# A change to a kernel

A Trainium2 kernel in Tile. Each change is traced through the code before it is run; then its result is given, and at the end why.

## The inputs

From the reference program:

~~~python
D_MODEL = 1024
BATCH = 1
SEQ = 1024
DEPTH = 1
N_MIXERS = 2
EPS = 1e-6
GDN_QK_HEADS = 8
GDN_V_HEADS = 16
GDN_HEAD_DIM = 128
GDN_CONV = 4
GDN_CHUNK = 64
GDN_QK_W = GDN_QK_HEADS * GDN_HEAD_DIM
GDN_V_W = GDN_V_HEADS * GDN_HEAD_DIM
GDN_CONV_W = 2 * GDN_QK_W + GDN_V_W
GDN_IN = GDN_CONV_W + GDN_V_W + 2 * GDN_V_HEADS
NSA_HEADS = 16
NSA_GROUPS = 4
NSA_HPG = NSA_HEADS // NSA_GROUPS
NSA_HEAD_DIM = 64
NSA_CMP_LEN = 32
NSA_CMP_STRIDE = 16
NSA_SLC_LEN = 64
NSA_TOP_K = 8
NSA_WINDOW = 512
NSA_QBLOCK = 128
NSA_Q_W = NSA_HEADS * NSA_HEAD_DIM
NSA_KV_W = NSA_GROUPS * NSA_HEAD_DIM
NSA_IN = 2 * NSA_Q_W + 6 * NSA_KV_W + 3 * NSA_HEADS
REL_BUCKETS = 32
REL_MAX_DIST = 128
NEG_INF = -1e30
kernel_name = 'hybrid_gdn_nsa_adaln'
_drawn_inputs = setup_inputs
def setup_inputs(seed: int = 0) -> dict:
    key = jax.random.key(seed)
    ks = jax.random.split(key, 20)
    n_a = (DEPTH + N_MIXERS - 1) // N_MIXERS
    n_b = DEPTH // N_MIXERS
    nrm = lambda k, shape, scale: jax.random.normal(k, shape, jnp.float32) * scale
    dt = jnp.exp(jax.random.uniform(ks[7], (n_a, GDN_V_HEADS), jnp.float32, math.log(1e-3), math.log(1e-1)))
    return {
        'x': nrm(ks[0], (BATCH, SEQ, D_MODEL), 1.0),
        'c': nrm(ks[1], (BATCH, D_MODEL), 1.0),
        'ada_w': nrm(ks[2], (DEPTH, D_MODEL, 3 * D_MODEL), D_MODEL ** -0.5),
        'ada_b': nrm(ks[3], (DEPTH, 3 * D_MODEL), 0.01),
        'norm_g': 1.0 + nrm(ks[4], (DEPTH, D_MODEL), 0.05),
        'gdn_w_in': nrm(ks[5], (n_a, D_MODEL, GDN_IN), D_MODEL ** -0.5),
        'gdn_conv_w': nrm(ks[6], (n_a, GDN_CONV, GDN_CONV_W), GDN_CONV ** -0.5),
        'gdn_a_log': jnp.log(jax.random.uniform(ks[8], (n_a, GDN_V_HEADS), jnp.float32, 1.0, 16.0)),
        'gdn_dt_bias': dt + jnp.log(-jnp.expm1(-dt)),
        'gdn_norm_w': 1.0 + nrm(ks[9], (n_a, GDN_HEAD_DIM), 0.05),
        'gdn_w_out': nrm(ks[10], (n_a, GDN_V_W, D_MODEL), GDN_V_W ** -0.5),
        'nsa_w_in': nrm(ks[11], (n_b, D_MODEL, NSA_IN), D_MODEL ** -0.5),
        'nsa_cmp_pos': nrm(ks[12], (n_b, 2, NSA_CMP_LEN, NSA_HEAD_DIM), 0.1),
        'nsa_cmp_w1': nrm(ks[13], (n_b, 2, NSA_CMP_LEN * NSA_HEAD_DIM, NSA_HEAD_DIM), (NSA_CMP_LEN * NSA_HEAD_DIM) ** -0.5),
        'nsa_cmp_w2': nrm(ks[14], (n_b, 2, NSA_HEAD_DIM, NSA_HEAD_DIM), NSA_HEAD_DIM ** -0.5),
        'nsa_w_out': nrm(ks[15], (n_b, NSA_Q_W, D_MODEL), NSA_Q_W ** -0.5),
        'rel_bias': nrm(ks[16], (REL_BUCKETS, NSA_HEADS), 0.5),
        'final_g': 1.0 + nrm(ks[17], (D_MODEL,), 0.05),
    }
def setup_inputs(seed=0):
    import zlib
    import numpy as np
    out = dict(_drawn_inputs(seed))
    spreads = {}
    factors = {'ada_b': 5.087}
    for name, (base, spread) in spreads.items():
        noise = np.random.default_rng([zlib.crc32(name.encode()), seed]).standard_normal(out[name].shape)
        drawn = base * np.exp(spread * noise) if base else spread * noise
        out[name] = jnp.asarray(drawn.astype(out[name].dtype))
    for name, factor in factors.items():
        out[name] = (out[name] * factor).astype(out[name].dtype)
    return out
~~~

## The kernel

This version passes the check below. Parts that the changes do not touch are left out, as marked.

~~~python
import itertools
from contextlib import ExitStack
import concourse.bass as bass
import concourse.tile as tile
from concourse import mybir
from concourse._compat import with_exitstack
from concourse.masks import make_identity
F32 = mybir.dt.float32
F32R = mybir.dt.float32r
BF16 = mybir.dt.bfloat16
AF = mybir.ActivationFunctionType
ALU = mybir.AluOpType
PSUM = bass.MemoryType.PSUM
DRAM = bass.MemoryType.DRAM
P = 128
EPS = 1e-6
NEG = -1e30
XB, WB = 8, 3
WA0 = 7
EV_ACT = (0, 1, 3, 5)
KV = (0, 0, 6, 6, 6, 6, 6, 7)
# ... lines 22 to 28 stand in the diff
NE = 15
# ... lines 30 to 44 stand in the diff
            if a.end is None:
                return None
            t = max(t, a.end + (LATS if a.eng == self.eng else LAT))
# ... lines 48 to 59 stand in the diff
        return op
    def mark(self):
        op = Op()
        op.end = self.now
        return op
    def hold(self, tag, readers):
        ops = []
        self.held.setdefault(tag, []).append((ops, readers))
        return ops
    def avail(self, tag, bufs):
        left = [(o, n) for o, n in self.held.get(tag, []) if len(o) < n or any(not self.done(a) for a in o)]
        self.held[tag] = left
        return len(left) < bufs
    def done(self, *ops):
        return all(o is None or (o.end is not None and o.end + LATP <= self.now) for o in ops)
    def advance(self, upto):
        while True:
            best = None
            for eng, q in self.queue.items():
                if not q:
                    continue
                free = self.free.get(eng, 0)
                ready = [(max(t, free), op) for op in q[:80] if (t := op.start()) is not None]
# ... lines 83 to 86 left out
                if best is None or t < best[0]:
                    best = (t, eng, op)
            if best is None or best[0] > upto:
                return
            t, eng, op = best
            self.queue[eng].remove(op)
            op.fn()
            if op.table and op.table != self.table:
                t, self.table = t + TABLE, op.table
            op.end = t + op.cost
# ... lines 97 to 103 left out
def gdn_layer(ctx: ExitStack, tc: tile.TileContext, x, c, ada_w, ada_b, norm_g, w_in, conv_w, a_log, dt_bias,
              norm_w, w_out, final_g, out):
    nc = tc.nc
    B, T, D = x.shape
    KT = D // P
    NT = T // P
    HQ = 8
    HV = 16
    NTAP = conv_w.shape[1]
    TH = 512
    NHALF = T // TH
    NCT = 32
    Z0 = NCT * P
# ... lines 117 to 120 left out
    const = ctx.enter_context(tc.tile_pool(name="const", bufs=1))
    wpool = ctx.enter_context(tc.tile_pool(name="wpool", bufs=2))
# ... lines 123 to 133 left out
    nc.gpsimd.affine_select(triu, ones, pattern=[[1, P]], compare_op=ALU.is_ge, fill=0.0, base=0,
                            channel_multiplier=-1)
    mask = const.tile([P, P], F32, name="mask")
# ... lines 137 to 142 left out
    GS = [P, NT, HV]
    beta = const.tile(GS, F32, name="beta")
    ngc = const.tile(GS, F32, name="ngc")
# ... lines 146 to 153 left out
    def h_part(hf, part, dtype=F32R):
        name = f"h{hf}{part}"
        return hpool.tile([P, 4, TH], dtype, name=name, tag=name, bufs=1)
# ... lines 157 to 159 left out
        nc.gpsimd.tensor_tensor(lo, raw, hi.bitcast(F32), op=ALU.subtract)
    wv = w_in.rearrange("(k p) n -> p k n", p=P)
    ahead = {}
    def load_w(c0, m, pool, hi_tag="whi", lo_tag="wlo", bufs=2):
        if c0 in ahead:
            return ahead.pop(c0)
        hi = pool.tile([P, KT, P], F32R, name=hi_tag, tag=hi_tag, bufs=bufs)
        lo = pool.tile([P, KT, P], F32R, name=lo_tag, tag=lo_tag, bufs=bufs)
        for k4 in range(0, KT, 4):
            ks = slice(k4, k4 + 4)
            raw = wpool.tile([P, 4, P], F32, name="wraw", tag="wraw", bufs=3)
# ... lines 171 to 173 left out
    def project_k(w, m, half, ps, k):
        hi, lo = w
# ... lines 176 to 182 left out
        return pp.tile(list(shape), F32, name=tag, tag=tag, bufs=nbuf.get(tag, 1))
    p0 = ExitStack()
    q0 = p0.enter_context(tc.tile_pool(name="q0", bufs=1))
    rows = q0.tile([41, P], F32, name="rows")
# ... lines 187 to 235 left out
    def ada_slice(wa, accs, ks=range(KT), k0=0):
# ... lines 237 to 254 left out
    def modulate(i):
# ... lines 256 to 267 left out
        for hf in range(NHALF):
            s = slice(hf * TH, (hf + 1) * TH)
            nc.scalar.activation(xT[:, i, s], xT[:, i, s], AF.Identity, scale=scale_c[:, i:i + 1],
                                 bias=shift_c[:, i:i + 1])
# ... lines 272 to 279 left out
        for hf in range(NHALF):
# ... lines 281 to 285 left out
    def gates(ptb, held):
# ... lines 287 to 292 left out
        V = lambda fn, *after, cost=330: order.put("dve", cost, fn, after, rank=0)
        A = lambda fn, *after: order.put("act", 350, fn, after, table="exp")
        order.put("pool", 300, lambda: nc.gpsimd.tensor_tensor(below, ones, triu, op=ALU.subtract))
        h0 = order.put("act", 300, lambda: nc.scalar.copy(pba, ptb[:, :, 3 * HV:]), holds=held)
        h1 = order.put("act", 300, lambda: nc.scalar.copy(pbb, ptb[:, :, 2 * HV:3 * HV]), holds=held)
        h0 = V(lambda: nc.vector.tensor_tensor(pba, pba, ptb[:, :, HV:2 * HV], op=ALU.add), h0)
# ... lines 299 to 325 left out
        order.gc = order.put("sp", DMA, lambda: nc.sync.dma_start(out=gc_dram.rearrange("h n c -> (h n) c"), in_=grow),
                             (a,))
# ... lines 328 to 332 left out
        order.gate = (d, e, f, b)
# ... lines 334 to 340 left out
    def first_w(j, load=False):
        c0, m = first[j]
        if load:
            raw = q0.tile([P, D], F32, name="w0raw", tag="xt", bufs=XB)[:, :KT * m].rearrange("p (k n) -> p k n", n=m)
# ... lines 345 to 350 left out
    def first_lo(j):
        hi, lo = w0[j][:, :, 0], w0[j][:, :, 1]
        nc.vector.tensor_tensor(lo, raw0[j], hi.bitcast(F32), op=ALU.subtract)
# ... lines 354 to 364 left out
    with tc.manual_schedule(engines={nc.tensor.engine, nc.vector.engine, nc.scalar.engine, nc.gpsimd.engine}):
# ... lines 366 to 400 left out
        for i in range(KT):
# ... lines 402 to 410 left out
            for hf in range(NHALF):
                first_project(i, 2, hf)
            units += [(i, j, hf) for hf in range(NHALF) for j in range(2)]
            if i == 0:
# ... lines 415 to 417 left out
                nc.scalar.activation(nea, nea, AF.Exp)
            if i in PRE:
                c0 = (9, 1)[PRE.index(i)] * P
                ahead[c0] = load_w(c0, P, wpool)
# ... lines 422 to 425 left out
    cp = ctx.enter_context(tc.tile_pool(name="cp", bufs=2))
# ... lines 427 to 431 left out
    order = Order()
    order.table = "exp"
    act, vec, pool = (lambda fn, n, *after, **kw: order.put("act", AC.get(n, n), fn, after, **kw),
                      lambda fn, n, *after, **kw: order.put("dve", VC.get(n, n), fn, after, **kw),
                      lambda fn, n, *after, **kw: order.put("pool", n, fn, after, **kw))
    load = lambda fn, *after, **kw: order.put("sp", DMA, fn, after, **kw)
    done, free = order.done, lambda tag: order.avail(tag, nbuf.get(tag, 1))
    rings = {}
    def ring(tag, bufs):
        r = rings.setdefault(tag, [])
        r.append([])
        return (r[-bufs - 1] if len(r) > bufs else []), r[-1]
# ... lines 444 to 461 stand in the diff
                                                                     op1=ALU.add), 512, *d)]
            mine += d
            self.prev = xb, a
            return act(lambda: nc.scalar.activation(dst, dst, AF.Silu), 512, *d, table="silu")
    def new_kq():
        return [cp.tile([P, 2, TH], F32, name="kq", tag="kq", bufs=4) for _ in range(NHALF)]
    wq, wready = [], {}
    def loader():
        while True:
            yield lambda: bool(wq) and order.avail("w", 2)
            c0 = wq.pop(0)
            held = order.hold("w", 1)
            if c0 in ahead:
                wready[c0] = ahead.pop(c0), (), held
                continue
            hi = wpool.tile([P, KT, P], F32R, name="whi", tag="whi", bufs=2)
            lo = wpool.tile([P, KT, P], F32R, name="wlo", tag="wlo", bufs=2)
            ops = []
            for k4 in range(0, KT, 4):
                yield lambda: order.avail("wraw", 3)
                raw = wpool.tile([P, 4, P], F32, name="wraw", tag="wraw", bufs=3)
# ... lines 483 to 491 stand in the diff
        (hi, lo), _, held = wready[c0]
        ps, ph = bank("pj"), order.hold("pj", 1 if c0 >= Z0 else 2)
        for k in range(KT):
            for n, (a, b) in enumerate(((hi, h_hi), (hi, h_lo), (lo, h_hi))):
                nc.tensor.matmul(ps, lhsT=a[:, k], rhs=b[half][k // 4][:, k % 4], start=(k == 0 and n == 0),
                                 stop=(k == KT - 1 and n == 2))
                order.now += MM
                if k < KT - 1 or n < 2:
                    yield None
        if last:
            held.append(order.mark())
        return ps, ph
    def trans(readers):
        return bank("tr", (P, 4, P)), order.hold("tr", readers)
    class Group:
        def __init__(self, gi):
            self.kq, self.kqop = None, [[None, None] for _ in range(NHALF)]
            self.gated = [0, 0]
            self.passed = [Op() for _ in range(NHALF)]
            self.vop, self.ats, self.inverted = {}, None, [False, False]
            self.nop, self.TTop, self.normed, self.left = [], {}, False, None
        def gone(self):
            return self.left is not None and all(o.end is not None for o in self.left)
    def proj_kq(gi, G):
        G.kq = []
        old = Gs[gi - 2] if gi > 1 else None
        for j, ct in ((0, 8 + gi), (1, gi)):
            cv = Conv(ct)
            for hf in range(NHALF):
                if j == 0:
                    yield lambda: not old or done(old.passed[hf])
                    G.kq.append(cp.tile([P, 2, TH], F32, name="kq", tag="kq", bufs=4))
                ps, ph = yield from project(ct * P, hf, hf == NHALF - 1)
                G.kqop[hf][j] = cv(ps, ph, G.kq[hf][:, j], [old.passed[hf]] if old else [])
                yield None
    def norms(gi, G):
        G.em, G.ktok, G.rinv, G.oeps, G.brk, G.bkd, G.TT = [], [], [], [], [], [], []
        h0 = 2 * gi
        yield lambda: hasattr(order, "gate") and done(*order.gate, order.gc) and (gi < 2 or Gs[gi - 2].gone())
        em = cp.tile([P, 2, NT, P], F32, name="em", tag="em", bufs=2)
        d = load(lambda: nc.sync.dma_start(
# ... lines 533 to 543 stand in the diff
        G.normed = True
    def half_norms(h0, G, em, hf):
        n0 = 4 * hf
        ssk = cp.tile([P, 4], F32, name="ssk", tag="ssk")
        ssq = cp.tile([P, 4], F32, name="ssq", tag="ssq")
        ktok = cp.tile([P, 4, P], F32, name="ktok", tag="ktok", bufs=4)
        yield lambda: G.kqop[hf][0] and done(G.kqop[hf][0]) and free("tr")
        pk, held = trans(5)
        for j in range(4):
            nc.tensor.transpose(pk[:, j], G.kq[hf][:, 0, j * P:(j + 1) * P], ident)
        order.now += TP
        kt = act(lambda: nc.scalar.copy(ktok, pk), 512, holds=held)
        k = [act(lambda j=j: nc.scalar.activation(pk[:, j], pk[:, j], AF.Square, accum_out=ssk[:, j:j + 1]), 282,
                 kt, holds=held) for j in range(4)]
        yield lambda: G.kqop[hf][1] and done(G.kqop[hf][1]) and free("tr")
        pq, held = trans(4)
        for j in range(4):
            nc.tensor.transpose(pq[:, j], G.kq[hf][:, 1, j * P:(j + 1) * P], ident)
        order.now += TP
        q = [act(lambda j=j: nc.scalar.activation(pq[:, j], pq[:, j], AF.Square, accum_out=ssq[:, j:j + 1]), 282,
                 holds=held) for j in range(4)]
# ... lines 565 to 568 left out
        d = vec(lambda: nc.vector.tensor_scalar_add(ssk, ssk, EPS), 150, *k)
        r = pool(lambda: nc.gpsimd.tensor_tensor(rinv, ssk, pos_half[:, :4], op=ALU.pow), 1000, d)
        d = vec(lambda: nc.vector.reciprocal(ssk, ssk), 180, r)
        o = vec(lambda: nc.vector.tensor_scalar(oeps, ssq, EPS, EPS * P, op0=ALU.add, op1=ALU.mult), 150, *q)
        b = vec(lambda n0=n0: nc.vector.tensor_tensor(
            brk, beta[:, n0:n0 + 4, h0:h0 + 2], ssk[:, :, None].to_broadcast([P, 4, 2]), op=ALU.mult), 170, d)
        f = vec(lambda n0=n0: nc.vector.tensor_tensor(bkd, brk, kdec[:, n0:n0 + 4, h0:h0 + 2], op=ALU.mult), 170, b)
        G.nop.append((kt, r, o, b, f))
        for have, new in ((G.em, em[:, :, n0:n0 + 4]), (G.ktok, ktok), (G.rinv, rinv), (G.oeps, oeps), (G.brk, brk),
                          (G.bkd, bkd)):
            have.append(new)
    def stage_a(gi, G):
        yield lambda: G.nop
        kq, ats, old = G.kq, [], Gs[gi - 1] if gi else None
        D1 = dram.tile([16, P, 32], F32, name="D1", tag="D1", bufs=2)
        D2 = dram.tile([16, 4, 16, 2, 32], F32, name="D2", tag="D2", bufs=2)
        G.emop2, st1 = [], []
        for hf in range(NHALF):
            yield lambda: len(G.nop) > hf
            em, brk = G.em[hf], G.brk[hf]
            at, ops = None, []
            for j in range(4):
                js = slice(j * P, (j + 1) * P)
                yield lambda: len(G.nop) > hf and done(*G.emop[hf], G.nop[hf][3]) and free("tr") and (not old or not old.ats or old.inverted[hf])
                at = at or cp.tile([P, 8, P], F32, name="at", tag="at", bufs=2)
# ... lines 594 to 596 left out
                a = [vec(lambda h=h, j=j, pg2=pg2, at=at, em=em, brk=brk: nc.vector.scalar_tensor_tensor(
                    at[:, 2 * j + h], pg2[:, 0], brk[:, j, h:h + 1], em[:, h, j], op0=ALU.mult, op1=ALU.mult), 128,
                         holds=held) for h in range(2)]
# ... lines 600 to 626 left out
        G.d2 = [load(lambda p=p: nc.sync.dma_start(out=D2[:, :, :, p, :].rearrange("u b m i -> (u b) m i"),
                                                   in_=tb[64 * p:64 * p + 64]), *d) for p in range(2)]
        G.ats, G.D2, G.inverted = ats, D2, [False, False]
        yield from levels(gi, G, 0)
        yield from levels(gi, G, 1)
    def levels(gi, G, hf):
        TT = TTs[(2 * gi + hf) % 3]
        at = G.ats[hf]
# ... lines 635 to 646 left out
        pa, held = trans(2)
# ... lines 648 to 657 left out
        yield lambda: done(*n) and free("tr")
        px, held = trans(3)
# ... lines 660 to 664 left out
        order.now += 700
        x = [vec(lambda: nc.vector.transpose(TE[32:64, :, 0:32], px[0:32, :, :32]), 440, rank=0, holds=held)]
        x += [vec(lambda: nc.vector.tensor_copy(tt[0:32, :, 32:64], px[0:32, :, :32]), 400, x[0], rank=0, holds=held),
              vec(lambda: nc.vector.tensor_copy(tt[64:96, :, 96:128], px[64:96, :, :32]), 400, x[0], rank=0, holds=held)]
        yield lambda: done(x[0]) and free("tr")
        pb, held = trans(1)
# ... lines 671 to 673 left out
        order.now += 800
        pn2 = cp.tile([P, 8, 64], F32, name="pn2", tag="pn2", bufs=1)
        m = act(lambda: nc.scalar.mul(pn2[64:128], pb[64:128], -1.0), 590, rank=0, holds=held)
        yield lambda: done(m, *x) and free("tr")
        pc, held = trans(1)
# ... lines 679 to 681 left out
        order.now += 800
        G.TTop[hf] = vec(lambda: nc.vector.tensor_copy(tt[0:64, :, 64:128], pc[0:64]), 620, rank=0, holds=held)
        G.inverted[hf] = True
        yield None
    def values(gi, G, more):
        G.vtok = []
        def turn(vT, h, hf, over):
            pv, held = trans(1)
            for j in range(4):
                nc.tensor.transpose(pv[:, j], vT[:, j * P:(j + 1) * P], ident)
            order.now += TP
            over.end = order.now
            G.vop[hf, h] = vec(lambda: nc.vector.tensor_tensor(
# ... lines 695 to 704 stand in the diff
                    ps, ph = yield from project(ct * P, hf, hf == NHALF - 1)
                    yield lambda: len(waiting) < VB
                    vT = cp.tile([P, TH], F32, name="vT", tag="vT", bufs=VB)
                    old, mine = ring("vT", VB)
# ... lines 709 to 714 stand in the diff
        waiting = []
        source = itertools.chain(tiles(), more or [])
        end = object()
        y = next(source, end)
        while y is not end:
            if ready():
                turn(*waiting.pop(0)[1:])
                yield None
            elif y is None:
                yield None
                y = next(source, end)
            else:
                yield lambda: y() or ready()
                if y():
                    y = next(source, end)
# ... lines 730 to 733 left out
    def out_gate(head, G):
        for hf in range(NHALF):
            ps, ph = yield from project(Z0 + head * P, hf, hf == NHALF - 1)
            yield lambda: order.avail("sz", 2)
            sz, held = cp.tile([P, TH], F32, name="sz", tag="sz"), order.hold("sz", 1)
            def store(hf=hf, sz=sz):
                nc.sync.dma_start(out=z_dram[head, :, hf * TH:(hf + 1) * TH], in_=sz)
                G.gated[hf] += 1
            load(store, act(lambda ps=ps, sz=sz: nc.scalar.activation(sz, ps, AF.Silu), 512, rank=0, table="silu",
                            holds=ph), holds=held)
            yield None
    late, zs = [], {}
    def fetch():
        for G, gi, n, *_ in late:
            if (gi, n) not in zs and len(zs) < ZB and G.gated[n // 4] == 2:
                z = cp.tile([P, 2, P], F32, name="z", tag="z", bufs=ZB)
                zs[gi, n] = z, load(lambda z=z, n=n, h=2 * gi: nc.sync.dma_start(
                    out=z, in_=z_dram[h:h + 2, :, n * P:(n + 1) * P].rearrange("h e t -> e h t")))
    def finish():
        G, gi, n, o, op = late.pop(0)
        pot, held = bank("pot", (P, 2, P)), order.hold("pot", 1)
# ... lines 755 to 770 left out
    def scan(gi, G):
        h0 = 2 * gi
# ... lines 773 to 793 left out
        for n in range(NT):
# ... lines 795 to 802 left out
            if n > 0:
# ... lines 804 to 810 left out
                if n < NT - 1:
                    sg = cp.tile([P, 2, P], F32, name="sg", tag="sg", bufs=1)
                    sgo = pool(lambda n=n, sg=sg: nc.gpsimd.tensor_tensor(
                        sg, st, gle[:, n, hs, None].to_broadcast([P, 2, P]), op=ALU.mult), 800, rank=0)
            else:
                r, ro = vtok[:, 0], []
            yield lambda: hf in G.TTop and done(*ro, G.TTop[hf], G.nop[hf][4], *G.emop2) and free("oq")
# ... lines 818 to 824 left out
            order.now += 2 * M2
            if n < NT - 1:
                vd = cp.tile([P, 2, P], F32, name="vd", tag="vd")
                vdo = vec(lambda pts=pts, vd=vd, bkd=bkd, j=j: nc.vector.tensor_tensor(
                    vd, pts, bkd[:, j, :, None].to_broadcast([P, 2, P]), op=ALU.mult), 256, rank=-1)
            vo = [act(lambda h=h, pts=pts, vh=vh, brk=brk, j=j: nc.scalar.mul(vh[:, h], pts[:, h], brk[:, j, h:h + 1]),
                      128, rank=0) for h in range(2)]
            oo = []
            if n > 0:
                nc.tensor.matmul(po[:, 0], lhsT=kq[:, 1, js], rhs=st, start=True, stop=True)
                order.now += M4
                oo = [act(lambda h=h, po=po, o=o, n=n: nc.scalar.mul(o[:, h], po[:, 0, h],
                                                                    egc[:, n, h0 + h:h0 + h + 1]), 128,
                          holds=held) for h in range(2)]
            if j == 3:
                G.passed[hf].end = order.now
            if n < NT - 1:
                yield lambda: done(vdo)
                nc.tensor.matmul(pks[:, 1], lhsT=G.ktok[hf][:, j], rhs=vd, start=True, stop=True)
                order.now += M4
                if n == 0:
                    sto = act(lambda pks=pks: nc.scalar.copy(st, pks[:, 1]), 256, rank=-1)
                else:
                    sto = vec(lambda pks=pks, sg=sg: nc.vector.tensor_tensor(st, sg, pks[:, 1], op=ALU.add), 256, sgo,
                              rank=-1)
# ... lines 850 to 856 stand in the diff
        yield lambda: Gs[RG - 1].left is not None
        gate_c = const.tile([P, KT], F32, name="gate_c")
        last = None
        for i in range(KT):
            accs = cp.tile([P, 2, P], F32, name="accg", tag="accg", bufs=1)
            for k4 in range(0, KT, 4):
                wa = cp.tile([P, 4, P], F32, name="wag", tag="wag", bufs=WGB)
                old, mine = ring("wag", WGB)
                d = load(lambda wa=wa, k4=k4, i=i: nc.sync.dma_start(out=wa, in_=av[:, k4:k4 + 4, 2, i]), *old)
                for k in range(k4, k4 + 4):
# ... lines 867 to 869 left out
                    else:
                        f = lambda a=a, wa=wa, k=k, k4=k4: nc.vector.scalar_tensor_tensor(
                            a, wa[:, k - k4], cols[:, k:k + 1], a, op0=ALU.mult, op1=ALU.add)
                    d = vec(f, 128, d, *([last] if k < 2 else []), rank=3)
                mine.append(d)
            d = vec(lambda accs=accs: nc.vector.tensor_tensor(accs[:, 0], accs[:, 0], accs[:, 1], op=ALU.add), 128, d,
                    rank=3)
            yield lambda: done(d) and free("tr")
            pg, held = trans(1)
            nc.tensor.matmul(pg[:, 0, 0:1], lhsT=accs[:, 0], rhs=ones[:, 0:1], start=True, stop=True)
            order.now += M2
            last = vec(lambda pg=pg, i=i: nc.vector.tensor_tensor(gate_c[:, i:i + 1], pg[:, 0, 0:1],
                                                                 cols[:, 32 + i:33 + i], op=ALU.add), 170, holds=held)
        yield lambda: done(last) and free("tr")
        pg, held = trans(1)
        nc.tensor.transpose(pg[:KT, 1], gate_c, ident)
        order.now += M2
        gate_r = cp.tile([KT, P], F32, name="gate_r", tag="accg", bufs=1)
        d = act(lambda: nc.scalar.copy(gate_r, pg[:KT, 1]), 250, holds=held)
        order.resid = load(lambda: nc.sync.dma_start(out=gate_dram, in_=gate_r), d)
        yield None
    def load_wo(kt, hf, hl):
        whi, wlo = hl
        raw = wpool.tile([P, TH], F32, name="woraw", tag="wraw", bufs=3)
# ... lines 894 to 897 left out
    def load_wo2(kt):
        hl = [wpool.tile([P, D], F32R, name=n, tag=t, bufs=2) for n, t in (("wohi", "whi"), ("wolo", "wlo"))]
        ww = []
        for hf in range(2):
            s = slice(hf * TH, (hf + 1) * TH)
            raw = wpool.tile([P, TH], F32, name="woraw", tag="wraw", bufs=3)
            nc.sync.dma_start(out=raw, in_=w_out[kt * P:(kt + 1) * P, s])
            split(raw, hl[0][:, s], hl[1][:, s])
            ww.append((hl[0][:, s], hl[1][:, s]))
        return ww
    def load_g(kt, tg, hl, pool=cp, tag="vT", bufs=2):
        src = pool.tile([P, TH], F32, name="gsrc", tag=tag, bufs=bufs)
        nc.sync.dma_start(out=src, in_=o_dram[kt, :, tg * TH:(tg + 1) * TH])
        ghi, glo = hl
        nc.scalar.copy(ghi, src)
        nc.vector.tensor_tensor(glo, src, ghi.bitcast(F32), op=ALU.subtract)
        return ghi, glo
    def out_product(acc, t, gw, ww, first, last):
        (ghi, glo), (whi, wlo) = gw, ww
        ts = slice(t * P, (t + 1) * P)
        for n, (a, b) in enumerate(((ghi, whi), (ghi, wlo), (glo, whi))):
            nc.tensor.matmul(acc, lhsT=a[:, ts], rhs=b, start=(first and n == 0), stop=(last and n == 2))
    wos, gos, rows32 = [], [], []
    rows_of = lambda tg, t: slice((tg * 4 + t) * P, (tg * 4 + t + 1) * P)
    xrs = {}
    def gated_add(acc, yt, tg, t, hf):
        s = slice(hf * TH, (hf + 1) * TH)
        nc.vector.tensor_tensor(yt[:, s], acc, gate_b[:, s], op=ALU.mult)
        nc.vector.tensor_tensor(yt[:, s], yt[:, s], xrs[tg, t][:, s], op=ALU.add)
    def x_rows(tg):
        if tg == 0:
            ts = rows32[2:]
        else:
            ts = [cp.tile([P, D], F32, name="xr", tag="kq", bufs=4) for _ in range(2)]
            both = cp.tile([P, 2, D], F32, name="xr2", tag="em", bufs=2)
            ts += [both[:, 0], both[:, 1]]
        for t in range(4):
            nc.sync.dma_start(out=ts[t], in_=x[rows_of(tg, t), :])
# ... lines 936 to 952 stand in the diff
            held = order.hold("sz", 1)
            ghi, glo = gos[kt]
            d = load(lambda: nc.sync.dma_start(out=src, in_=o_dram[kt, :, tg * TH:(tg + 1) * TH]))
            a = act(lambda: nc.scalar.copy(ghi, src), 512, d, last, rank=0)
            gop[tg, kt] = vec(lambda: nc.vector.tensor_tensor(glo, src, ghi.bitcast(F32), op=ALU.subtract), 512, a,
                              rank=0, holds=held)
        def w(kt, hf):
            whi, wlo = wset[hf][kt]
            raw = wpool.tile([P, TH], F32, name="woraw", tag="wraw", bufs=3)
            held = order.hold("wraw", 1)
            d = load(lambda: nc.sync.dma_start(out=raw, in_=w_out[kt * P:(kt + 1) * P, hf * TH:(hf + 1) * TH]))
            a = act(lambda: nc.scalar.copy(whi, raw), 512, d, last, rank=0)
            lo = lambda e: e.tensor_tensor(wlo, raw, whi.bitcast(F32), op=ALU.subtract)
# ... lines 966 to 978 stand in the diff
                g(kt, tg)
                if tg == 0:
# ... lines 981 to 1006 stand in the diff
                        out_product(acc, t, gos[kt], wset[hf][kt], kt == 0, kt == EARLY - 1)
                        order.now += 3 * 227
# ... lines 1009 to 1016 stand in the diff
                    mine.append(pool(lambda xr=xr, s=s, tmp=tmp: nc.gpsimd.tensor_tensor(xr[:, s], xr[:, s], tmp,
                                                                                        op=ALU.add), 1290, d, xop[tg, t]))
                    if tg == 0 and n == 3 and t == 1:
                        order.early0 = True
                    yield None
    class Run:
        def __init__(self, gen):
            self.gen, self.wait, self.over = gen, None, False
# ... lines 1025 to 1030 stand in the diff
                self.over = True
            return True
    def drive(runs, must):
        idle = 0
        while not all(r.over for r in must):
            order.advance(order.now)
            if any(r.step() for r in runs):
                idle = 0
            else:
# ... lines 1040 to 1056 stand in the diff
        streams0 = gates(ptb0, held)
        Gs[0].kq = new_kq()
        for j, ct in ((0, 8), (1, 0)):
            cv = Conv(ct)
            for hf in range(NHALF):
                Gs[0].kqop[hf][j] = cv(acc0[j][hf], order.hold("pj", 2) if j == 0 else [], Gs[0].kq[hf][:, j],
                                       tag="vtok", bufs=3)
        chain = itertools.chain.from_iterable
        def done_projecting():
# ... lines 1066 to 1074 stand in the diff
        scans = Run(chain(scan(gi, G) for gi, G in enumerate(Gs)))
        finishing, last = Run(outputs()), Run(early())
        drive([Run(loader()), Run(early_loads()), Run(streams0), scans, finishing,
               Run(chain(stage_a(gi, G) for gi, G in enumerate(Gs))), Run(chain(norms(gi, G) for gi, G in enumerate(Gs))),
               Run(residual_gate()),
               Run(chain([proj_kq(1, Gs[1])] + [values(gi, G, chain(others(gi))) for gi, G in enumerate(Gs)])), last],
# ... lines 1081 to 1087 stand in the diff
    for tg in range(2):
        acc = [[bank(banks[2 * t + hf]) for hf in range(2)] for t in range(4)]
        for kt in range(EARLY, HV - NLAST):
            ww = load_wo2(kt)
            gw = load_g(kt, tg, [cp.tile([P, TH], F32R, name=n, tag=t, bufs=b)
                                 for n, t, b in (("ghi", "ktok", 4), ("glo", "vtok", 3))])
            for t in range(4):
                for hf in range(2):
                    out_product(acc[t][hf], t, gw, ww[hf], kt == EARLY, False)
        if wlast is None:
            wos += [[cp.tile([P, TH], F32R, name=n, tag=t, bufs=b)
                        for n, t, b in (("wohi", "sz", 2), ("wolo", ("pn2", "tb")[hf], 1))] for hf in range(1)]
            wlast = [[load_wo(kt, hf, wos[2 * i + hf]) for hf in range(2)] for i, kt in enumerate(last)]
        glast = [load_g(kt, tg, gos[i]) for i, kt in enumerate(last)]
        def finish(rs, yt, ss, end):
            nc.vector.tensor_scalar(ss[:, 0:1], ss[:, 0:1], ss[:, 1:2], EPS, op0=ALU.add, op1=ALU.add)
            nc.gpsimd.tensor_tensor(ss[:, 0:1], ss[:, 0:1], neg_half[:, :1], op=ALU.pow)
            for hf in range(2):
                s = slice(hf * TH, (hf + 1) * TH)
                if end:
                    nc.vector.scalar_tensor_tensor(yt[:, s], yt[:, s], ss[:, 0:1], fg[:, s], op0=ALU.mult,
                                                   op1=ALU.mult)
                else:
                    nc.scalar.mul(yt[:, s], yt[:, s], ss[:, 0:1])
                    nc.gpsimd.tensor_tensor(yt[:, s], yt[:, s], fg[:, s], op=ALU.mult)
                nc.sync.dma_start(out=out[0, rs, s], in_=yt[:, s])
        with tc.manual_schedule(engines={nc.vector.engine}):
            for t in range(4):
                if tg == 0:
                    yt = cp.tile([P, D], F32, name="yt", tag=("at", "at", "ua", "at")[t], bufs=(2, 2, 1, 2)[t])
# ... lines 1118 to 1120 left out
                xr = xrs[tg, t]
                for hf in range(2):
                    for i, kt in enumerate(last):
# ... lines 1124 to 1130 left out
def kernel(**inputs):
# ... lines 1132 to 1136 left out
    for name in _INS:
        a = np.ascontiguousarray(inputs[name])
        arrays[f"in_{name}"] = a
        args.append(nc.dram_tensor(f"in_{name}", a.shape, mybir.dt.from_np(a.dtype), kind="ExternalInput").ap())
    args.append(nc.dram_tensor("out_0", inputs["x"].shape, F32, kind="ExternalOutput").ap())
# ... lines 1142 to 1145 left out
~~~

## The check

Each version is built for the chip and then run in the instruction-level simulator with its race detector on. The run must end, and the outputs must be finite and agree with the reference within bounds. A version can fail by a data race, a semaphore race, a deadlock, NaN or inf, wrong values, a read of memory that it has not written, or a refusal by the build. The simulator fills memory that was never written with NaN and refuses most reads of bytes that still belong to an earlier tile. Tile gives a tile its slot at its first write; tiles of one tag take their slots in the order in which the code first writes them, while other ready work may be reordered; a deadlock over slots is found when the kernel is built. The race detector takes semaphore waits and drains, with what follows from them, as order. Queue order serves between TensorE's matmuls and transposes, except in the row-tile case below; on another engine it does not order a compute instruction's write after an earlier compute instruction's read, whatever the distance. It also counts as data races, when nothing orders them, two engines on one PSUM bank and 32-partition quadrant, reads included; two matmuls from different row tiles of one tiling mode into one bank and quadrant; and two Pool instructions in which different Q7 cores both read or both write the same 16 partitions, the cores being counted from each operand's start partition. A wait on an engine's compute instruction covers its earlier compute instructions. Most reads of SBUF or PSUM bytes last written under another tensor's name are refused, padding included.

## Change 1, to the kernel above

~~~diff
--- before.py
+++ after.py
@@ -22,7 +22,7 @@
 WARM = 14
 PRE = (3, 5)
 ND, ND0 = 3, 2
-ZQ = (3, 2, 2, 2, 2, 2, 2, 1, 0)
+ZQ = (5, 2, 2, 2, 2, 2, 1, 0)
 RG = 1
 LAG, ZB, WGB, OB = 3, 5, 2, 3
 EARLY, NLAST = 4, 3
@@ -30,15 +30,15 @@
 VB = 2
 ORDERED = lambda nc: {nc.tensor.engine, nc.vector.engine, nc.scalar.engine, nc.gpsimd.engine, nc.sync.engine}
 MM, M4, M2, TP = 231, 430, 218, 436
-LATS, LAT, LATP, LATE = 50, 200, 300, 380
+LATS, LAT, LATP, LATE = 50, 200, 360, 380
 DMA = 2800
 TABLE = 1283
-AC = {512: 560, 256: 400, 128: 250}
-VC = {512: 750, 256: 360, 128: 280}
+AC = {512: 590, 256: 430, 128: 300}
+VC = {512: 755, 256: 385, 128: 300}
 class Op:
     def __init__(self, eng=None, cost=0, fn=None, after=(), rank=1, table=None, t0=0):
         self.eng, self.cost, self.fn, self.after, self.rank, self.table = eng, cost, fn, after, rank, table
-        self.t0, self.end = t0, None
+        self.t0, self.end, self.owner = t0, None, None
     def start(self):
         t = self.t0
         for a in self.after:
@@ -48,12 +48,13 @@
         return t
 class Order:
     def __init__(self):
-        self.now, self.table = 0, "silu"
+        self.now, self.table, self.owner = 0, "silu", None
         self.free = {"act": 0, "dve": 0, "pool": 0}
         self.queue = {"act": [], "dve": [], "pool": [], "sp": []}
         self.held = {}
     def put(self, eng, cost, fn, after=(), rank=1, table=None, holds=None):
         op = Op(eng, cost, fn, [a for a in after if a is not None], rank, table, self.now + LATE)
+        op.owner = self.owner
         self.queue[eng].append(op)
         if holds is not None:
             holds.append(op)
@@ -444,18 +445,18 @@
     class Conv:
         def __init__(self, ct):
             self.ct, self.prev = ct, None
-        def __call__(self, ps, held, dst, before=(), tag="xb", bufs=2):
+        def __call__(self, ps, held, dst, before=(), tag="xb", bufs=3):
             xb = cp.tile([P, TH + NTAP - 1], F32, name="xb", tag=tag, bufs=bufs)
             old, mine = ring(tag, bufs)
             if self.prev is None:
-                o = pool(lambda: nc.gpsimd.memset(xb[:, 0:NTAP - 1], 0.0), 110, *old)
+                o = vec(lambda: nc.vector.memset(xb[:, 0:NTAP - 1], 0.0), 100, *old, rank=0)
             else:
                 px, op = self.prev
                 o = vec(lambda: nc.vector.tensor_copy(xb[:, 0:NTAP - 1], px[:, TH:]), 150, op, *old, rank=0)
                 rings[tag][-2].append(o)
             a = act(lambda: nc.scalar.copy(xb[:, NTAP - 1:], ps), 512, *old, rank=0, holds=held)
             tp = taps[:, :, self.ct:self.ct + 1]
-            d = act(lambda: nc.scalar.mul(dst, ps, tp[:, NTAP - 1]), 580, *before, rank=0, holds=held)
+            d = act(lambda: nc.scalar.mul(dst, ps, tp[:, NTAP - 1]), 640, *before, rank=0, holds=held)
             d = [d, a, o]
             for j in range(NTAP - 1):
                 d = [vec(lambda j=j: nc.vector.scalar_tensor_tensor(dst, xb[:, j:j + TH], tp[:, j], dst, op0=ALU.mult,
@@ -483,9 +484,9 @@
                 r = order.hold("wraw", 1)
                 ks = slice(k4, k4 + 4)
                 d = load(lambda raw=raw, ks=ks, c0=c0: nc.sync.dma_start(out=raw, in_=wv[:, ks, c0:c0 + P]))
-                a = act(lambda raw=raw, ks=ks, hi=hi: nc.scalar.copy(hi[:, ks], raw), 512, d, rank=2)
+                a = act(lambda raw=raw, ks=ks, hi=hi: nc.scalar.copy(hi[:, ks], raw), 512, d, rank=1)
                 ops.append(vec(lambda raw=raw, ks=ks, hi=hi, lo=lo: nc.vector.tensor_tensor(
-                    lo[:, ks], raw, hi[:, ks].bitcast(F32), op=ALU.subtract), 720, a, rank=2, holds=r))
+                    lo[:, ks], raw, hi[:, ks].bitcast(F32), op=ALU.subtract), 720, a, rank=1, holds=r))
             wready[c0] = (hi, lo), ops, held
     def project(c0, half, last):
         yield lambda: c0 in wready and done(*wready[c0][1]) and free("pj")
@@ -533,11 +534,17 @@
             out=em.rearrange("p h n c -> p (h n c)"),
             in_=gc_dram[h0:h0 + 2].rearrange("h n c -> (h n c)")[None, :].to_broadcast([P, 2 * T])))
         d = order.put("sp", 2500, lambda: None, (d,))
-        e = [vec(lambda n=n, h=h: nc.vector.scalar_tensor_tensor(
-            em[:, h, n], em[:, h, n], ngc[:, n, h0 + h:h0 + h + 1], mask, op0=ALU.add, op1=ALU.add), 128, d, rank=2)
-             for n in range(NT) for h in range(2)]
-        G.emop = [[act(lambda x=em[:, h, n:n + 4]: nc.scalar.activation(x, x, AF.Exp), 512, *e[2 * n:2 * n + 8], rank=2,
-                       table="exp") for h in range(2)] for n in range(0, NT, 4)]
+        G.emop = []
+        for n in range(0, NT, 4):
+            f = []
+            for h in range(2):
+                m = pool(lambda x=em[:, h, n:n + 4]: nc.gpsimd.affine_select(
+                    x, x, pattern=[[0, 4], [1, P]], compare_op=ALU.is_ge, fill=NEG, base=0, channel_multiplier=-1),
+                         1000, d, rank=2)
+                f += [act(lambda n=n, h=h: nc.scalar.activation(em[:, h, n], em[:, h, n], AF.Exp,
+                                                                bias=ngc[:, n, h0 + h:h0 + h + 1]), 128, m, rank=2,
+                          table="exp") for n in range(n, n + 4)]
+            G.emop.append(f)
         for hf in range(NHALF):
             yield from half_norms(h0, G, em, hf)
             yield None
@@ -695,10 +702,12 @@
                 G.vtok[hf][:, :, h], pv, G.rinv[hf][:, :, None].to_broadcast([P, 4, P]), op=ALU.mult), 620,
                 G.nop[hf][1], rank=0, holds=held)
         def tiles():
-            for h in range(2):
-                ct = 16 + 2 * gi + h
-                cv = Conv(ct)
-                for hf in range(NHALF):
+            cvs = [Conv(16 + 2 * gi + h) for h in range(2)]
+            places = [(h, hf) for h in range(2) for hf in range(NHALF)]
+            if gi == HQ - 1:
+                places = [(h, hf) for hf in range(NHALF) for h in range(2)]
+            for h, hf in places:
+                    ct, cv = 16 + 2 * gi + h, cvs[h]
                     if h == 0:
                         yield lambda: 2 * gi + hf < 3 or done(Gs[gi - 2 + hf].passed[1 - hf])
                         G.vtok.append(cp.tile([P, 4, 2, P], F32, name="vtok", tag="vtok", bufs=3))
@@ -709,6 +718,7 @@
                     over = Op()
                     mine.append(over)
                     waiting.append((cv(ps, ph, vT, old), vT, h, hf, over))
+                    order.halves += gi == HQ - 1
                     yield None
         def ready():
             return waiting and done(waiting[0][0]) and len(G.nop) > waiting[0][3] and free("tr")
@@ -850,7 +860,7 @@
             pend = (n, po, vh, vo, o, oo, held)
             yield lambda: done(*vo)
         second(*pend)
-        G.left = [op for q in order.queue.values() for op in q]
+        G.left = [op for q in order.queue.values() for op in q if op.owner is order.owner]
         yield None
     never = Op()
     def residual_gate():
@@ -936,17 +946,12 @@
             xrs[tg, t] = ts[t]
     wset, wop, gop, xop = [[], []], {}, {}, {}
     def early_loads():
-        yield lambda: not order.projecting
+        yield lambda: order.halves == 2
         t0 = [h_part(0, n) for n in ("hia", "hib", "loa", "lob")]
         for kt in range(4):
             wos.append((t0[0][:, kt], t0[1][:, kt]))
             gos.append((t0[2][:, kt], t0[3][:, kt]))
-        t1 = h_part(1, "hia")
-        wos.append((t1[:, 0], t1[:, 1]))
-        gos.append((t1[:, 2], t1[:, 3]))
-        for n in ("hib", "loa", "lob"):
-            t1 = h_part(1, n, F32)
-            rows32.extend(t1[:, i:i + 2].rearrange("p a b -> p (a b)") for i in (0, 2))
+        wset[0] = wos[:EARLY]
         last = order.mark()
         def g(kt, tg):
             src = cp.tile([P, TH], F32, name="gsrc", tag="sz", bufs=2)
@@ -966,13 +971,7 @@
             wop[hf, kt] = (vec(lambda: lo(nc.vector), 512, a, holds=held) if kt % 2 else
                            pool(lambda: lo(nc.gpsimd), 1290, a, rank=0, holds=held))
         for tg in range(2):
-            if tg == 0:
-                wset[0] = wos[:EARLY]
-                for i in range(EARLY // 2):
-                    hi, lo = [wpool.tile([P, 2, TH], F32R, name=n, tag=t, bufs=2)
-                              for n, t in (("wohi", "whi"), ("wolo", "wlo"))]
-                    wset[1] += [(hi[:, n], lo[:, n]) for n in range(2)]
-            else:
+            if tg:
                 yield lambda: order.early0 and Gs[HQ - 2].gone()
             for kt in range(EARLY):
                 yield lambda: order.avail("sz", 2)
@@ -981,26 +980,38 @@
                     yield lambda: order.avail("wraw", 3)
                     w(kt, 0)
             if tg == 0:
+                yield lambda: not order.projecting
+                last = order.mark()
+                t1 = h_part(1, "hia")
+                wos.append((t1[:, 0], t1[:, 1]))
+                gos.append((t1[:, 2], t1[:, 3]))
+                for n in ("hib", "loa", "lob"):
+                    t1 = h_part(1, n, F32)
+                    rows32.extend(t1[:, i:i + 2].rearrange("p a b -> p (a b)") for i in (0, 2))
                 xop["gate"] = load(lambda: nc.sync.dma_start(
                     out=rows32[0], in_=gate_dram.rearrange("k p -> (k p)")[None, :].to_broadcast([P, D])), last)
+                for i in range(EARLY // 2):
+                    hi, lo = [wpool.tile([P, 2, TH], F32R, name=n, tag=t, bufs=2)
+                              for n, t in (("wohi", "whi"), ("wolo", "wlo"))]
+                    wset[1] += [(hi[:, n], lo[:, n]) for n in range(2)]
                 ts = rows32[2:]
             else:
                 ts = [cp.tile([P, D], F32, name="xr", tag="kq", bufs=4) for _ in range(2)]
                 both = cp.tile([P, 2, D], F32, name="xr2", tag="em", bufs=2)
                 ts += [both[:, 0], both[:, 1]]
             for t in range(4):
+                if tg == 0:
+                    yield lambda: order.avail("wraw", 3)
+                    w(t, 1)
                 xop[tg, t] = load(lambda t=t, tg=tg, ts=ts: nc.sync.dma_start(out=ts[t], in_=x[rows_of(tg, t), :]), last)
                 xrs[tg, t] = ts[t]
-            if tg == 0:
-                for kt in range(EARLY):
-                    yield lambda: order.avail("wraw", 3)
-                    w(kt, 1)
+        xop["g"] = load(lambda: nc.sync.dma_start(out=rows32[1], in_=final_g[None, :].to_broadcast([P, D])), last)
     def early():
         for tg in range(2):
             for n in range(4):
                 hf = (0, 0, 1, 1)[n] ^ tg
                 for t in ((0, 1), (2, 3), (2, 3), (0, 1))[n]:
-                    yield lambda: free("pj") and (tg, 0) in gop and (hf, 0) in wop
+                    yield lambda: free("pj") and (tg, 0) in gop and (hf, 0) in wop and (tg, t) in xop
                     acc, held = bank("pj"), order.hold("pj", 1)
                     for kt in range(EARLY):
                         yield lambda: (tg, kt) in gop and (hf, kt) in wop and done(gop[tg, kt], wop[hf, kt])
@@ -1009,8 +1020,8 @@
                         if kt < EARLY - 1:
                             yield None
                     s = slice(hf * TH, (hf + 1) * TH)
-                    tmp = cp.tile([P, TH], F32, name="tmp", tag="xb")
-                    old, mine = ring("xb", 2)
+                    tmp = cp.tile([P, TH], F32, name="tmp", tag="xb", bufs=3)
+                    old, mine = ring("xb", 3)
                     d = vec(lambda acc=acc, s=s, tmp=tmp: nc.vector.tensor_tensor(tmp, acc, rows32[0][:, s], op=ALU.mult),
                             512, *old, xop["gate"], rank=0, holds=held)
                     xr = xrs[tg, t]
@@ -1025,6 +1036,7 @@
         def step(self):
             if self.over or self.wait and not self.wait():
                 return False
+            order.owner = self
             try:
                 self.wait = next(self.gen)
             except StopIteration:
@@ -1040,17 +1052,18 @@
                 order.now += 50
                 idle += 1
                 assert idle < 20000, [r.gen for r in must if not r.over]
-    order.projecting, order.early0 = True, False
+    order.projecting, order.early0, order.halves = True, False, 0
     Gs = [Group(gi) for gi in range(HQ)]
     zgates = [out_gate(head, Gs[head // 2]) for head in range(HV)]
     zheads = list(range(HV))
-    rows = []
-    for gi in range(-1, HQ):
-        heads, zheads = zheads[:ZQ[gi + 1]], zheads[ZQ[gi + 1]:]
-        tiles = [16 + 2 * (gi + 1) + h for h in range(2)] if gi + 1 < HQ else []
-        pair = [8 + gi + 2, gi + 2] if gi + 2 < HQ else []
-        zc = [Z0 + h * P for h in heads]
-        wq += ([c * P for c in pair + tiles] + zc) if gi < 0 else zc + [c * P for c in tiles + pair]
+    for gi in range(HQ):
+        heads, zheads = zheads[:ZQ[gi]], zheads[ZQ[gi]:]
+        if gi == 0:
+            wq += [9 * P, P]
+        wq += [(16 + 2 * gi + h) * P for h in range(2)] + [Z0 + h * P for h in heads[:-1]]
+        if 0 < gi < HQ - 1:
+            wq += [(8 + gi + 1) * P, (gi + 1) * P]
+        wq += [Z0 + h * P for h in heads[-1:]]
     with tc.manual_schedule(engines=ORDERED(nc)):
         order.now = 2500
         held = order.hold("tr", 4)
@@ -1066,9 +1079,11 @@
             order.projecting = False
             yield None
         def others(gi):
+            heads = list(itertools.islice(zgates, ZQ[gi]))
+            yield from heads[:-1]
             if gi + 1 < HQ and gi > 0:
                 yield proj_kq(gi + 1, Gs[gi + 1])
-            yield from itertools.islice(zgates, sum(ZQ[:2]) if gi == 0 else ZQ[gi + 1])
+            yield from heads[-1:]
             if gi == HQ - 1:
                 yield done_projecting()
         zgates = iter(zgates)
@@ -1081,7 +1096,6 @@
               [scans, finishing, last])
         order.flush()
     gate_b, fg = rows32[:2]
-    nc.sync.dma_start(out=fg, in_=final_g[None, :].to_broadcast([P, D]))
     banks = ["pj", "pj", "tr", "tr", "ks", "oq", "ts", "pot"]
     last = range(HV - NLAST, HV)
     wlast = None
~~~

### Trace

**Step 1. The hunks in order.**
- `ZQ` goes from nine entries to eight.
- The costs `LATP`, `AC` and `VC` change; `Op` and `Order` gain `owner`.
- `Conv`: tag `xb` goes from 2 to 3 slots, and the memset moves from Pool to VectorE.
- The loader's ranks go from 2 to 1.
- `norms`: a VectorE add of `ngc` and `mask` becomes a Pool `affine_select` plus an Exp with bias, touching `em` and `G.emop`.
- `values.tiles`: the last group's order changes and `order.halves` appears.
- `G.left` is filtered by owner.
- `early_loads`: starts at `halves == 2`; the h1 tiles, `whi`/`wlo` and `rows32` come later; the `final_g` load moves in.
- `early`: waits for `(tg, t) in xop`; `tmp` takes 3 `xb` slots.
- `wq` and `others` are reordered; the late `fg` load is removed.

**Step 2. Do `wq` and the projections agree?** A mismatch would hang, since only two `w` slots exist. ZQ sums to 5+2+2+2+2+2+1+0 = 16.
- Consumer: `proj_kq(1)` takes 9 then 1; `values(0)` takes 16, 17; `others(0)` takes heads 0 to 3, skips `proj_kq` because `gi > 0` fails, then takes head 4. `wq` for gi=0: 9, 1, 16, 17, Z0 to Z3, Z4. Equal.
- gi=3: tiles 22, 23, head 9, `proj_kq(4)` with 12 then 4, head 10. `wq`: 22, 23, Z9, 12, 4, Z10. Equal.
- gi=6: 28, 29, no head, 15, 7, Z15. gi=7: 30, 31 only; `0 < gi < HQ - 1` excludes a pair.

The sequences agree, and the `ahead` keys 9·P and P are still the first two.

**Step 3. Can a late gate stall the scans?** Group g needs heads 2g and 2g+1. Cumulative heads are 5, 7, 9, 11, 13, 15, 16, so group 2 is complete within gi=1, group 5 within gi=4 and group 7 within gi=6. `proj_kq(gi+1)` waits on `Gs[gi-1].passed`, whose heads were projected earlier. No cycle appears.

**Step 4. The last group's order.** `places` is (0,0), (1,0), (0,1), (1,1).
- `project(30·P, 0, False)` leaves weight 30 held while 31 is used: two slots, and nothing remains in `wq`.
- `vtok` is appended at h=0 for hf 0, then hf 1, so `G.vtok[hf]` indexes correctly. Its waits are `Gs[5].passed[1]` and `Gs[6].passed[0]`, which fit three slots.

**Step 5. Does the `xb` ring still describe its readers?** Call the four tiles A, B, C, D. C's `o` copies from `px` = A, but `rings[tag][-2].append(o)` records it on B. D reuses A's slot, and its `old` is A's list without that reader. This is a real bookkeeping error.

Could D's first write be issued before C's copy? C's copy depends on A's `a` and on the list of the tile before A; it is rank 0. D's call follows another full projection, 24 matmuls at 231, about 5500 units. The copy is issued long before by `order.advance`. Real ordering between D's write and the read of A is not made by this list either: Tile's release of A includes every accessor. With two slots D and C would have crowded A and B; three slots keep A alive while C is written.

In the ring list the next tile, `tmp`, falls on B's entry, and B is read by D's copy. `tmp` needs `not order.projecting`, then loads and 12 matmuls, so that copy is issued well before. The misplacement costs nothing.

**Step 6. The VectorE memset.** `xb[:, 0:3]` in F32 on SBUF is legal. It is in `d = [d, a, o]`, so the first tap waits for it. Its bytes are disjoint from ScalarE's copy.

**Step 7. The mask by `affine_select`.** For `x = em[:, h, n:n+4]`, [128, 4, 128], `[[0, 4], [1, P]]` with multiplier -1 keeps c − p ≥ 0 and fills −1e30 elsewhere, repeated for four chunks. `triu` uses the same predicate. The old `mask`'s body is left out, so equality with it on the diagonal cannot be read directly; its place beside `triu` and the decay's use fit c ≥ p.

Is the value the same? Before: exp(g + ngc + mask). Now: exp(x + ngc) through the bias; the Trainium skill's ScalarE page gives func(scale·in + bias) with a [128,1] bias. Masked entries remain about −1e30 and give 0. All of `em` is SBUF, so Pool may touch it; every operand of the new `affine_select` calls starts at partition 0, so among these calls cores do not cross partitions.

Scope: in `for n in range(n, n + 4)` the first iterable is evaluated with the outer n (0 or 4), and the lambda binds n and h. `G.emop[hf]` now has eight ops instead of two; the printed reader uses `*G.emop[hf]`. Any other reader is left out. `ngc` is covered by `done(*order.gate, ...)`.

**Step 8. `owner` and `G.left`.** `step` sets `order.owner = self` before `next`, and `put` copies it. `scans` is one Run, so `left` holds the scan's operations. Are other readers of group tiles missed? Scan waits for `G.TTop`, `G.emop2`, and its `vtok` values, so stage A and `values` work is finished by then. `finish` operations put after `left` was taken were outside the old list too, and they belong to later chunks than those already queued. Closed on the printed lines; the slot count of `oeps` is left out.

**Step 9. Early reuse of the h0 tiles.** `halves` reaches 2 after (1,0)'s `cv`, when all 24 matmuls of each half-0 projection are emitted. Does any half-0 projection remain? ZQ[7] is 0, `proj_kq(7)` ran in `others(6)`, and the remaining places have hf=1. So none. Can the equality be missed? `drive` uses `any`, which stops at the first run that steps; `early_loads` stands ahead of the `values` run, and the third projection has many yields. It is seen. ScalarE's writes wait through Tile on matmuls already queued.

The `sz` slots are free of further `out_gate` calls, and `wraw` is governed by `order.avail`.

**Step 10. After `not order.projecting`.** h1 tiles, `whi` and `wlo` are allocated only now, after weights 30 and 31 were last read. `rows32` gets six entries: index 0 gate, 1 `fg`, 2 to 5 x rows. `w(t, 1)` for t=0..3 finds `wset[1]` with four pairs.

Does `early` meet a missing name? It waits `(tg, t) in xop`; `xrs` is set with no yield between, and `rows32[0]` and `xop["gate"]` precede. Inner waits cover `(hf, kt) in wop`.

The `gate_dram` read has no printed edge on `order.resid`; it still starts after projecting, with `residual_gate` eligible since group 0's end, about seven groups earlier.

**Step 11. `final_g`.** `early_loads` is not in `must`, yet the load is put in the same step as `xop[1, 3]`, for which `early` waits; `order.flush()` follows. So `fg` is written under the `hib` tile before its reads in the tail.

**Step 12. Space.** One more `xb` slot is 515·4 = 2060 bytes per partition plus padding. The total cannot be formed from the printed lines.

**Step 13. Weighing.** The only disagreement found is the ring entry in Step 5, which is a scheduling hint and is satisfied by time. The riskiest new access is the overwrite of the h0 tiles during the last projections; `yield lambda: order.halves == 2` together with the half-major `places` closes it. Remaining doubt lies in unseen readers of `G.emop`, the hidden mask and SBUF room. The forecast is that the version passes.

Verdict before the run: it passes the check (chance of passing: 82 in 100).

### Result

The version passed the check. It also gave the right result on a Trainium2 chip.

## Why change 1 passed

A near version deadlocked:

~~~text
DeadlockException: Deadlock detected!
Tile xb_9159 (needed by I-9167, InstTensorCopy from kernel.py::454) is waiting for a slot of tag 'xb' (without tag= or offset=, a tile's tag is its name) of pool 'cp' (bufs=2); all of that tag's slots are held by xb_8724, xb_9032.
If the tiles on a line above must be live at the same time, raise bufs= for their tag or give some of them another tag.
  line 1145, in kernel: with tile.TileContext(nc) as tc:
~~~

From that version to this one (the hunks that bear on the fault; 10 others are left out):

~~~diff
--- before.py
+++ after.py
@@ -445,5 +446,5 @@
         def __init__(self, ct):
             self.ct, self.prev = ct, None
-        def __call__(self, ps, held, dst, before=(), tag="xb", bufs=2):
+        def __call__(self, ps, held, dst, before=(), tag="xb", bufs=3):
             xb = cp.tile([P, TH + NTAP - 1], F32, name="xb", tag=tag, bufs=bufs)
             old, mine = ring(tag, bufs)
@@ -1014,6 +1021,6 @@
                             yield None
                     s = slice(hf * TH, (hf + 1) * TH)
-                    tmp = cp.tile([P, TH], F32, name="tmp", tag="xb")
-                    old, mine = ring("xb", 2)
+                    tmp = cp.tile([P, TH], F32, name="tmp", tag="xb", bufs=3)
+                    old, mine = ring("xb", 3)
                     d = vec(lambda acc=acc, s=s, tmp=tmp: nc.vector.tensor_tensor(tmp, acc, rows32[0][:, s], op=ALU.mult),
                             512, *old, xop["gate"], rank=0, holds=held)
~~~

The likeliest break is the last group's new order. For `gi == HQ - 1`, `places` runs (h0,hf0), (h1,hf0), (h0,hf1), (h1,hf1): tiles A, B, C, D. Each head has its own `Conv`, so C's `nc.vector.tensor_copy(xb[:, 0:NTAP - 1], px[:, TH:])` reads A's tail although B came between. A cannot be released before that copy, and the copy itself writes C.

With `bufs=2`, A and B fill both slots: C waits for a slot that only its own copy can free. The near version keeps this order and `bufs=2`. Its message says so: `xb_9159`, needed by `I-9167, InstTensorCopy`, waits while `xb_8724` and `xb_9032` hold all slots. That these are C, A and B is likely; the names do not say.

`bufs=3` in `Conv.__call__` gives C a third slot. C's copy then runs, A is released, and D takes A's slot while B stays live for D's copy. `tmp` and `ring("xb", 3)` follow the same count. The kernel before the change went head by head, so `px` was always the immediately preceding tile and two slots sufficed.

The deciding rule, slot at first write and slot deadlock found at build, is stated with the check and confirmed by the message. The near version yields no program.

The trace in hindsight. Step 5 decided it: it saw C read A across B, and "three slots keep A alive while C is written" is the line that matters. It did not spell out that with two slots C alone blocks on its own copy, and Step 13 ranked the h0 overwrite as riskier; the near run points to `xb`.



Step 7 rested partly on the hidden body of `mask`, Step 8 on a left-out slot count, and Step 12 on a total that cannot be formed. The result settles these for this version: the masked values agree, slots and space suffice, and the misfiled ring entry in `rings[tag][-2]` causes no failure.

To carry over. When a loop over tiles is reordered so that two carried chains interleave, count for each tag how many tiles are live at the first write of the next one, including the tile that this very write reads, and compare with `bufs`.
